# A change to a kernel

A Trainium2 kernel in raw Bass for eight cores. Each change is traced through the code before it is run; then its result is given, and at the end why.

## The inputs

From the reference program:

~~~python
D_MODEL = 1024
BATCH = 8
SEQ = 4096
DEPTH = 2
DEC_BATCH = 8
DEC_SEQ = 16
PAST_LEN = 1024
CHUNK = 64
N_EVEN = (DEPTH + 1) // 2
N_ODD = DEPTH // 2
MIX_W = D_MODEL // 2
PROJ_W = 5 * MIX_W
CONV_A_W = 31
CONV_B_W = 3
HEAD_DIM_C = 64
N_HEADS_C = MIX_W // HEAD_DIM_C
BAND_CHUNKS = 8
ATT_WINDOW = BAND_CHUNKS * CHUNK
BAND = ATT_WINDOW + CHUNK
REL_CLIP = 4 * CHUNK
SGU_CHUNK = 128
SGU_GROUPS = 4
SGU_GDIM = MIX_W // SGU_GROUPS
FFN_HIDDEN = ((8 * D_MODEL // 3 + 255) // 256) * 256
NEG_INF = -1e30
kernel_name = 'hybrid_streaming_conv_band_attn_sgu_step'
def setup_inputs(seed: int = 0) -> dict:
    key = jax.random.key(seed)
    ks = jax.random.split(key, 32)
    att_cache = min(ATT_WINDOW, PAST_LEN)
    def nrm(k, shape, scale):
        return jax.random.normal(k, shape, jnp.float32) * scale
    return {
        'x_prompt': nrm(ks[0], (BATCH, SEQ, D_MODEL), 1.0),
        'x_sample': nrm(ks[1], (DEC_BATCH, DEC_SEQ, D_MODEL), 1.0),
        'cache_conv_a': nrm(ks[2], (N_EVEN, DEC_BATCH, CONV_A_W - 1, MIX_W), 0.5),
        'cache_conv_b': nrm(ks[3], (N_EVEN, DEC_BATCH, CONV_B_W - 1, MIX_W), 0.5),
        'cache_k': nrm(ks[4], (N_ODD, DEC_BATCH, att_cache, N_HEADS_C, HEAD_DIM_C), 1.0),
        'cache_v': nrm(ks[5], (N_ODD, DEC_BATCH, att_cache, N_HEADS_C, HEAD_DIM_C), 1.0),
        'norm_mix_even': 1.0 + nrm(ks[6], (N_EVEN, D_MODEL), 0.1),
        'w_in_even': nrm(ks[7], (N_EVEN, D_MODEL, PROJ_W), D_MODEL ** -0.5),
        'conv_a_w': nrm(ks[8], (N_EVEN, CONV_A_W, MIX_W), CONV_A_W ** -0.5),
        'conv_a_b': nrm(ks[9], (N_EVEN, MIX_W), 0.01),
        'ln_a_g': 1.0 + nrm(ks[10], (N_EVEN, MIX_W), 0.1),
        'ln_a_b': nrm(ks[11], (N_EVEN, MIX_W), 0.01),
        'conv_b_w': nrm(ks[12], (N_EVEN, CONV_B_W, MIX_W), CONV_B_W ** -0.5),
        'w_out_even': nrm(ks[13], (N_EVEN, 2 * MIX_W, D_MODEL), (2 * MIX_W) ** -0.5),
        'norm_mix_odd': 1.0 + nrm(ks[14], (N_ODD, D_MODEL), 0.1),
        'w_in_odd': nrm(ks[15], (N_ODD, D_MODEL, PROJ_W), D_MODEL ** -0.5),
        'q_norm_g': 1.0 + nrm(ks[16], (N_ODD, HEAD_DIM_C), 0.1),
        'k_norm_g': 1.0 + nrm(ks[17], (N_ODD, HEAD_DIM_C), 0.1),
        'rel_bias': nrm(ks[18], (N_ODD, N_HEADS_C, 2 * REL_CLIP + 1), 0.1),
        'sgu_ln_g': 1.0 + nrm(ks[19], (N_ODD, MIX_W), 0.1),
        'sgu_ln_b': nrm(ks[20], (N_ODD, MIX_W), 0.01),
        'sgu_w': nrm(ks[21], (N_ODD, SGU_GROUPS, SGU_CHUNK, SGU_CHUNK), SGU_CHUNK ** -0.5),
        'sgu_b': 1.0 + nrm(ks[22], (N_ODD, SGU_GROUPS, SGU_CHUNK), 0.1),
        'w_out_odd': nrm(ks[23], (N_ODD, 2 * MIX_W, D_MODEL), (2 * MIX_W) ** -0.5),
        'norm_ffn': 1.0 + nrm(ks[24], (DEPTH, D_MODEL), 0.1),
        'w_gate_up': nrm(ks[25], (DEPTH, D_MODEL, 2 * FFN_HIDDEN), D_MODEL ** -0.5),
        'w_down': nrm(ks[26], (DEPTH, FFN_HIDDEN, D_MODEL), FFN_HIDDEN ** -0.5),
    }
~~~

## The kernel

This version passes the check below. Parts that the changes do not touch are left out, as marked.

~~~python
import os
from contextlib import ExitStack
import numpy as np
import concourse.bass as bass
import concourse.mybir as mybir
from concourse.bass_utils import run_bass_kernel_spmd
F32 = mybir.dt.float32
BF16 = mybir.dt.bfloat16
AF = mybir.ActivationFunctionType
ALU = mybir.AluOpType
AXX = mybir.AxisListType.X
D = 1024
TT = 512
SEQ = 4096
NS = 16
NPT = SEQ // TT
NEG = -30000.0
SLOT = 4096
KB = 12
# ... lines 20 to 24 left out
        self.psum = psum
# ... lines 26 to 29 left out
class Sched:
# ... lines 31 to 40 left out
    def tensor(self, name, nbytes, psum=False):
# ... lines 42 to 53 left out
        p0, base = (off // pstep, off % pstep)
# ... lines 55 to 141 left out
        need = {}
# ... lines 143 to 174 left out
    def add(self, eng, fn, rd, wr, cost):
        ids = self.deps(eng, rd, wr)
        w, start = self.waits(eng, ids)
        self.n[eng] += 1
        val = self.n[eng]
        self.t[eng] = start + cost
        ev = len(self.evs)
        self.evs.append((eng, val, start + cost, self.know[eng]))
        self.note(eng, ev, rd, wr)
        self.ops[eng].append((fn, w, eng, 1))
        return ev
    def dma(self, eng, fn, sem, rd, wr, us, issue=0.07, load=False):
        bs = self.batches.setdefault(sem, [])
        ids = self.deps("dma_" + sem, rd, wr)
        if bs and any(self.evs[i][:2] == (sem, len(bs) - 1) for i in self.deps("dma_" + sem, rd, [])):
            bs[-1]["closed"] = True
        extra = []
        if not bs or bs[-1]["closed"]:
            if bs:
                extra.append((sem, len(bs) - 1))
# ... lines 195 to 223 left out
        self.evs.append((sem, k, 0.0, None))
        self.note("dma_" + sem, ev, rd, wr)
        self.ops[eng].append((fn, w, sem, 16))
        return ev
class Seg:
    def __init__(self, reads=(), psum=True, slot=False, flag=None):
        self.reads = [x if isinstance(x, tuple) else (x, 0.0) for x in reads]
        self.psum = psum
        self.slot = slot
        self.flag = [] if flag is None else (list(flag) if isinstance(flag, list) else [flag])
class Thread:
    def __init__(self, name, gen):
        self.name = name
        self.gen = gen
        self.pos = 0
        self.seg = None
        self.done = False
    def step(self, val):
        try:
            self.seg = self.gen.send(val)
        except StopIteration:
            self.done = True
            self.seg = None
def build_program(n_tiles=NPT):
    nc = bass.Bass("TRN2", target_bir_lowering=False)
    S = Sched()
    def din(name, shape):
        return nc.dram_tensor(name, list(shape), F32, kind="ExternalInput").ap()
    def dout(name, shape):
        return nc.dram_tensor(name, list(shape), F32, kind="ExternalOutput").ap()
    xp = din("xp", [NPT, 128, 8, TT]); xs = din("xs", [128, 8, NS])
# ... lines 255 to 257 left out
    rb = din("rb", [8, 513]); slg = din("slg", [512]); slb = din("slb", [512])
    sw = din("sw", [128, 4, 128]); sb = din("sb", [1, 512]); w = din("w", [96, 128, 2048])
    yp = dout("yp", [NPT, 128, 8, TT]); ys = dout("ys", [128, 8, NS])
    cap = dout("cap", [128, 4, 30]); cbp = dout("cbp", [128, 4, 2])
    kp = dout("kp", [128, 4, 512]); vp = dout("vp", [512, 512])
    cas = dout("cas", [128, 4, 30]); cbs = dout("cbs", [128, 4, 2])
    ks = dout("ks", [128, 4, NS]); vs = dout("vs", [NS, 512]); svs = dout("svs", [NS, 512])
    ext_a = nc.dram_tensor("ext_a", [8, 512], F32, kind="Internal")
    ext_b = nc.dram_tensor("ext_b", [8, 128 * 513], F32, kind="Internal")
    S.tensor("ext_a", 4 * 8 * 512)
    S.tensor("ext_b", 64)
    with ExitStack() as es:
        def sb_t(name, shape, dt):
            S.tensor(name, int(np.prod(shape[1:])) * (4 if dt == F32 else 2))
            return es.enter_context(nc.sbuf_tensor(name, list(shape), dt))
        ps = es.enter_context(nc.psum_tensor("ps", [128, 8, 512], F32))
        S.tensor("ps", 16384, True)
        U = [sb_t("U%d" % i, [128, 8192], F32) for i in range(2)]
        xT = [sb_t("xT%d" % i, [128, 8, TT], F32) for i in range(2)]
        hT = [sb_t("hT%d" % i, [128, 8, TT], BF16) for i in range(2)]
        cat2 = [sb_t("cat%d" % i, [128, 4, TT], BF16) for i in range(2)]
        rs = [sb_t("rs%d" % i, [128, TT], F32) for i in range(2)]
        ring = sb_t("ring", [128, 9, 8, 256], BF16)
        kT = sb_t("kT", [128, 4, KB * 128], BF16)
        Vb = sb_t("Vb", [128, KB, 512], BF16)
        convW = sb_t("convW", [128, 128, 32], BF16)
        Tb = sb_t("Tb", [128, 3, 8, 128], BF16)
        ident = sb_t("ident", [128, 128], F32)
        identb = sb_t("identb", [128, 128], BF16)
        o1024 = sb_t("o1024", [128, 128], BF16)
        o512 = sb_t("o512", [128, 128], BF16)
        blk64 = sb_t("blk64", [128, 128], BF16)
        ones1 = sb_t("ones1", [128, 128], BF16)
        vecT = sb_t("vecT", [128, 72], F32)
        wsT = sb_t("wsT", [128, 4, 128], BF16)
        Bt = sb_t("Bt", [128, 4, 128], F32)
        hist_a = sb_t("hist_a", [128, 2, 4, 32], BF16)
        hist_b = sb_t("hist_b", [128, 2, 4, 8], F32)
        tailA = sb_t("tailA", [128, 4, 32], F32)
        eps6 = sb_t("eps6", [128, 8], F32)
        eps5 = sb_t("eps5", [128, 8], F32)
        st6 = sb_t("st6", [128, 3, 4, 16], F32)
        mv = sb_t("mv", [128, 3, 4, 2], F32)
        rsd = sb_t("rsd", [128, 3, 8], F32)
        SM = sb_t("SM", [128, 560], F32)
        def f32v(t, off, *shape):
            n = int(np.prod(shape))
            return shaped(t[:, off // 4:off // 4 + n], shape)
        def bf16v(t, off, *shape):
            n = int(np.prod(shape))
            return shaped(t[:, off // 2:off // 2 + n], shape)
        def shaped(v, shape):
# ... lines 310 to 321 left out
        def pt(ap):
            return not isinstance(ap, (int, float, type(None)))
        def nel(ap):
            n = 1
# ... lines 326 to 331 stand in the diff
                if scale is not None:
                    kw["scale"] = scale
                if bias is not None:
# ... lines 335 to 341 stand in the diff
            return S.add("dve", lambda e: e.tensor_tensor(out=out, in0=in0, in1=in1, op=op), [in0, in1], [out], dcost(in0))
        def stt(out, in0, scalar, in1, op0, op1):
            rd = [in0, in1] + ([scalar] if pt(scalar) else [])
            return S.add("dve", lambda e: e.scalar_tensor_tensor(out=out, in0=in0, scalar=scalar, in1=in1, op0=op0, op1=op1),
                         rd, [out], dcost(in0, 1))
        def ts(out, in0, s1, s2, op0, op1=None, eng="dve"):
            def fn(e):
                if op1 is None:
                    return e.tensor_scalar(out=out, in0=in0, scalar1=s1, scalar2=None, op0=op0)
                return e.tensor_scalar(out=out, in0=in0, scalar1=s1, scalar2=s2, op0=op0, op1=op1)
            rd = [in0] + [x for x in (s1, s2) if pt(x)]
            return S.add(eng, fn, rd, [out], dcost(in0, 1))
        def cp(eng, out, in_):
            if eng == "act":
                return act(out, in_, AF.Copy)
            return S.add(eng, lambda e: e.tensor_copy(out=out, in_=in_), [in_], [out], dcost(in_))
        def memset(eng, out, val):
            return S.add(eng, lambda e: e.memset(out, val), [], [out], 0.1 + nel(out) / 960.0)
        def mm(out, lhsT, rhs, start, stop):
            n = nel(rhs)
            c = max(n / 2400.0, 0.03) * (4 if rhs.dtype == F32 else 1)
            small = lhsT.ap[0][1] <= 64 or nel(lhsT) <= 64
            if small:
                c = c * (0.3 if nel(lhsT) <= 32 else 0.55) + 0.005
            return S.add("pe", lambda e: e.matmul(out, lhsT, rhs, start=start, stop=stop), [lhsT, rhs], [out], c)
        def dma(eng, out, in_, sem, us=0.5, issue=None, load=False):
            if issue is None:
                issue = 0.9 if eng == "pool" else 0.1
            return S.dma(eng, lambda e: e.dma_start(out=out, in_=in_), sem, [in_], [out], us, issue, load)
        pairs_free = [0, 2, 4, 6]
        def p_release(b):
            pairs_free.append(b)
# ... lines 374 to 382 left out
        ring_bufs = list(range(7))
        users = {}
        def load_next():
            while len(loaded) < total and ring_bufs:
                g = len(loaded)
                s = ring_bufs.pop(0)
                nk = slot_k[g % NPS]
                dma("pool", ring[:, s, 0:nk, :], wv[g % NPS][:, 0:nk, :], "ring%d" % s, us=3.7 * nk / 8, load=True)
                loaded.append(s)
# ... lines 392 to 399 left out
        flags = set()
        class Lane:
            pass
        def mklane(i):
# ... lines 404 to 407 left out
            u, ub = U[i], Ub[i]
# ... lines 409 to 411 left out
            L.rep = [bf16v(ub, 12672 + 4160 * c, 4, 520) for c in range(4)]
            L.rep2 = [bf16v(ub, 12672 + 8320 * p, 2, 4, 520) for p in range(2)]
            L.acv = [f32v(u, 8320, 2, 512), f32v(u, 12672, 2, 512)]
            L.xbf = [bf16v(ub, 16832, 2, 512), bf16v(ub, 20992, 2, 512)]
            L.sqc = [bf16v(ub, 18880, 2, 512), bf16v(ub, 23040, 2, 512)]
# ... lines 417 to 436 stand in the diff
                        ("qg", 1), ("kg", 1)):
            VC[name] = row
            row += n
        def ws(L, inp, ks, flag=None, first=True, last=True, bank=None, halves=2):
            reads = [(inp(k), -0.43 * j) for j, k in enumerate(ks)] if L.NT > 64 else [(inp(k), 0.0) for k in ks]
            b, sl = yield Seg(reads, psum=first, slot=True, flag=flag)
            if not first:
                b = bank
            for j, k in enumerate(ks):
                for i in range(2):
                    mm(ps[:, b + i, 0:L.NT], ring[:, sl, k if first and last else j, i * 128:(i + 1) * 128], inp(k),
                       first and j == 0, last and j == len(ks) - 1)
            consume(L)
            return b
        def residual(L, b, p, sq):
            x2 = L.xT[:, 2 * p:2 * p + 2, :]
            tt(x2, ps[:, b:b + 2, 0:L.NT], x2, ALU.add)
# ... lines 454 to 468 stand in the diff
            for p in range(4):
                b = yield from ws(L, inp, [4, 5, 6, 7, 0, 1, 2, 3])
                residual(L, b, p, sq)
        def ffn(L, layer, sq):
            flags.add("late")
            for j in range(11):
                b = yield from ws(L, h_in(L), list(range(8)))
                act(L.stmp, ps[:, b:b + 2, 0:L.NT], AF.Silu)
                p_release(b)
# ... lines 478 to 493 stand in the diff
            for h, src in ((0, xbf), (1, sqc)):
# ... lines 495 to 510 stand in the diff
                        scale=vecT[:, VC["lag"] + c:VC["lag"] + c + 1], bias=vecT[:, VC["lab"] + c:VC["lab"] + c + 1])
        def conv_evac(L, b, p, acv, xbf, sqc):
            for i in range(2):
                c = 2 * p + i
                cabc = vecT[:, VC["cab"] + c:VC["cab"] + c + 1]
# ... lines 516 to 521 stand in the diff
            for i in range(2):
                c = 2 * p + i
                for k in range(3):
                    wk = vecT[:, VC["cbw"] + 4 * k + c:VC["cbw"] + 4 * k + c + 1]
# ... lines 526 to 529 left out
        def lane_l0(L, t):
            inp = h_in(L)
            ha, hb = hist_a[:, (t + 1) % 2, :, :], hist_b[:, (t + 1) % 2, :, :]
            na, nb = hist_a[:, t % 2, :, :], hist_b[:, t % 2, :, :]
            last = t == n_tiles - 1
            def glu(p):
# ... lines 536 to 539 left out
                c2 = slice(2 * p, 2 * p + 2)
# ... lines 541 to 546 left out
                if last:
                    tt(tailA[:, c2, 0:30], ps[:, b:b + 2, 482:512], L.sc[:, :, 482:512], ALU.mult)
                p_release(b)
                cp("dve", na[:, c2, 0:30], L.abuf[:, c2, 512:542])
                flags.add(("ha", t, p))
# ... lines 552 to 558 stand in the diff
                    c = 2 * p + i
                    for r in range(8):
# ... lines 561 to 567 stand in the diff
                p_release(b)
            def hslot(p):
                b = yield from ws(L, inp, list(range(8)), flag=("hb", t - 1, p) if t > 0 else None)
                c2 = slice(2 * p, 2 * p + 2)
                if t > 0:
                    cp("dve", L.z[:, :, 0:2], hb[:, c2, 0:2])
                else:
                    memset("dve", L.z[:, :, 0:2], 0.0)
                tt(L.z[:, :, 2:514], ps[:, b:b + 2, :], L.sc, ALU.mult)
                p_release(b)
                cp("dve", nb[:, c2, 0:2], L.z[:, :, 512:514])
                flags.add(("hb", t, p))
                conv3(L, p, L.z, L.sc)
            def bslot(p):
# ... lines 582 to 618 stand in the diff
            kb0 = 4 * t
            def as_seg():
                b, sl = yield Seg([L.hT[:, k, :] for k in range(8)], slot=True)
                for tb in range(4):
                    for k in range(8):
                        mm(ps[:, b + tb // 2, (tb % 2) * 256:(tb % 2) * 256 + 256], L.hT[:, k, tb * 128:(tb + 1) * 128],
# ... lines 625 to 657 stand in the diff
                cp("act", Vb[:, kb0 % KB:kb0 % KB + 4, h * 256:h * 256 + 256], src)
                if last:
# ... lines 660 to 666 stand in the diff
                    g = 2 * p + i
                    for tb in range(4):
                        mm(ps[:, b + i, tb * 128:(tb + 1) * 128], L.svn[:, tb, g * 128:(g + 1) * 128], wsT[:, g, :], True, True)
                for i in range(2):
                    g = 2 * p + i
                    stt(L.s_sb[:, i, :].rearrange("p (a b) -> p a b", a=4), ps[:, b + i, :].rearrange("p (a b) -> p a b", a=4),
                        vecT[:, VC["slg"] + g:VC["slg"] + g + 1], bcast(Bt[:, g, :], [[0, 4], [1, 128]]), ALU.mult, ALU.add)
                p_release(b)
# ... lines 675 to 680 stand in the diff
            def jbs_of(qb):
                return [jb for jb in range(5) if 4 * t + qb - 4 + jb >= 0]
            def scores(qb):
                q0 = qb * 128
                for ji, jb in enumerate(jbs_of(qb)):
                    k0 = ((4 * t + qb - 4 + jb) % KB) * 128
                    b, _ = yield Seg([L.qT[:, :, q0:q0 + 128], kT[:, :, k0:k0 + 128]], flag=["Tb"] + ([("kv", t - 1)] if t > 0 else []))
# ... lines 688 to 691 left out
                    for c in range(4):
                        for par in range(2):
                            pb = par * 64
                            mm(ps[:, b + par, c * 128:(c + 1) * 128], kT[pb:pb + 64, c, k0:k0 + 128], L.qT[pb:pb + 64, c, q0:q0 + 128],
                               jb < 2, jb < 2 or c == 3)
                    E = L.E[qb % 2][ji]
# ... lines 698 to 701 left out
            def pv(qb):
                jbs = jbs_of(qb)
                Es = L.E[qb % 2][0:len(jbs)]
                b, _ = yield Seg(Es + [Vb[:, (4 * t + qb - 4 + jb) % KB, :] for jb in jbs])
# ... lines 706 to 709 left out
                for c in range(4):
                    for ji, jb in enumerate(jbs):
                        blk = (4 * t + qb - 4 + jb) % KB
                        for par in range(2):
                            h = 2 * c + par
                            mm(ps[64 * par:64 * par + 64, b + 1, c * 128:(c + 1) * 128], Vb[:, blk, h * 64:(h + 1) * 64],
# ... lines 716 to 721 stand in the diff
            yield from scores(0)
            for qb in range(4):
                if qb < 3:
                    yield from scores(qb + 1)
                yield from pv(qb)
        def lane_gen(L, tiles):
# ... lines 728 to 738 stand in the diff
                yield from norm(L, VC["nmo"], L.hT)
                yield from lane_l1(L, t)
                yield from norm(L, VC["nf"] + 8, L.sqU)
                yield from ffn(L, 1, None)
        def mksample():
# ... lines 744 to 747 left out
            def pf(*shape):
                n = int(np.prod(shape)) * 4
                o = SMP[0]
                SMP[0] += n
                return f32v(SM, o, *shape)
            def pb(*shape):
                n = int(np.prod(shape)) * 2
                o = SMP[0]
                SMP[0] += (n + 31) // 32 * 32
                return bf16v(SMb, o, *shape)
            L.xT = pf(8, NS)
            L.rs = pf(NS)
            L.hT = pb(8, NS)
            L.cat2 = pb(4, NS)
            L.qT = pb(4, NS)
# ... lines 763 to 770 stand in the diff
            rbv = ring[:, 7:9, :, :].rearrange("p a b c -> p (a b c)")
            L.stg = f32v(rf, 4096, 512)
            L.sV = bf16v(rbv, 6144, 512)
            L.svn = bf16v(rbv, 7168, 512)
            L.sab = f32v(rf, 0, 4, 48)
# ... lines 776 to 782 left out
            L.cawT = f32v(rf, 6144, 124)
            L.sq = bf16v(rbv, 7168, 8, NS)
            L.hid = bf16v(rbv, 0, 22, NS)
            L.stmp = f32v(rf, 704, 2, NS)
            L.slgB = f32v(rf, 0, 512)
# ... lines 788 to 793 stand in the diff
            dma("sp", L.xT, xs[:, :, :], "sx")
            dma("sp", L.sab[:, :, 0:30], cca[:, :, :], "sst")
            dma("sp", L.sz[:, :, 0:2], ccb[:, :, :], "sst")
            dma("sp", L.cawT, cawt[:, :], "sst")
            sq = L.sq
# ... lines 799 to 801 left out
            inp = h_in(L)
            al = list(range(8))
            for p in range(2):
                c2 = slice(2 * p, 2 * p + 2)
# ... lines 806 to 811 left out
                for i in range(2):
# ... lines 813 to 818 left out
                    dst = L.acv[p][:, i, :]
# ... lines 820 to 846 left out
            dma("sp", L.slgB[0:NT, :], bass.AP(tensor=slg.tensor, offset=0, ap=[[0, NT], [1, 512]]), "sx")
            dma("sp", L.slbB[0:NT, :], bass.AP(tensor=slb.tensor, offset=0, ap=[[0, NT], [1, 512]]), "sx")
# ... lines 849 to 856 left out
            for h in range(2):
                b = yield from as_seg(h == 0, b, h, 0)
                src, dst = ps[0:NT, b + h, 0:256], st6[0:NT, 2, 0, 6 * h:6 * h + 6]
                S.add("dve", lambda e, src=src, dst=dst: e.bn_stats(out=dst, in_=src), [src], [dst], 0.45)
            src, dst = st6[0:NT, 2, 0, 0:12], mv[0:NT, 2, 0, :]
# ... lines 862 to 864 left out
            ts(L.stg[0:NT, :].rearrange("p (a b) -> p a b", a=2), ps[0:NT, b:b + 2, 0:256],
               mv[0:NT, 2, 0, 0:1], rsd[0:NT, 2, 0:1], ALU.subtract, ALU.mult)
            p_release(b)
            cp("act", L.svn[0:NT, :], L.stg[0:NT, :])
            tt(L.stg[0:NT, :], L.stg[0:NT, :], L.slgB[0:NT, :], ALU.mult)
            tt(L.stg[0:NT, :], L.stg[0:NT, :], L.slbB[0:NT, :], ALU.add)
# ... lines 871 to 880 stand in the diff
                b = yield from as_seg(h == 0, b, h, 0)
            cp("act", L.sV[0:NT, :].rearrange("p (a b) -> p a b", a=2), ps[0:NT, b:b + 2, 0:256])
            cp("act", L.stg[0:NT, :].rearrange("p (a b) -> p a b", a=2), ps[0:NT, b:b + 2, 0:256])
            p_release(b)
            dma("sp", vs[:, :], L.stg[0:NT, :], "sst")
            for p in range(2):
                b, _ = yield Seg([L.svn[0:NT, :]], flag="pdone")
# ... lines 888 to 897 left out
            for jb in range(5):
                nk = 128 if jb < 4 else NT
                b, _ = yield Seg([L.qT, L.kT], flag="Tb")
# ... lines 901 to 933 left out
        lanes = [mklane(0), mklane(1)]
        smp = mksample()
        u1, u1b = U[1], Ub[1]
        swT = f32v(u1, 1024, 4, 128)
# ... lines 938 to 953 stand in the diff
        memset("dve", o512[:, :], 1.0 / 512)
        memset("dve", ones1[:, :], 1.0)
        memset("dve", onesf, 1.0)
# ... lines 957 to 976 stand in the diff
                      [swT[:, g, :]], [swm[:, g, :]], 0.4)
            cp("dve", wsT[:, :, :], swm)
            b, _ = yield Seg([swm, sbr[0:1, :]])
            mm(ps[:, b, :], onesf, swm.rearrange("p a b -> p (a b)"), True, True)
            mm(ps[:, b + 1, :], onesf[0:1, :], sbr[0:1, :], True, True)
            cp("dve", Bt[:, :, :], ps[:, b + 1, :].rearrange("p (a b) -> p a b", a=4))
            for g in range(4):
# ... lines 984 to 990 stand in the diff
                    dst = Tb[:, jb, par * 4:(par + 1) * 4, :]
                    S.dma("pool", lambda e, src=src, dst=dst: e.dma_start(out=dst, in_=src), "tb", [ext_b.ap()[0:1, 0:8]], [dst], 2.0, 0.9)
            memset("pool", Tb[64:128, 2, :, 0:64], NEG)
            flags.add("Tb")
        thP = Thread("P", prologue_gen())
        thA = Thread("A", lane_gen(lanes[0], list(range(0, n_tiles, 2))))
        thB = Thread("B", lane_gen(lanes[1], list(range(1, n_tiles, 2))))
# ... lines 998 to 1019 stand in the diff
                if seg.slot and th.pos >= len(loaded):
                    continue
                t = S.ready(seg.reads)
                if seg.slot:
                    t = max(t, S.ready([(ring[:, loaded[th.pos], 0:1, :], 0.0)]))
                b = None
# ... lines 1026 to 1032 stand in the diff
                    rank = 1
                elif th is thS:
                    rank = 2 if th.pos <= min(thA.pos, thB.pos + 1) else 4
                elif thA.done or thB.done:
                    rank = 3
# ... lines 1038 to 1041 left out
            t, rank, th, b = min((c for c in cand if c[0] <= t0 + 0.15), key=lambda c: c[1])
            seg = th.seg
            if seg.psum:
                pairs_free.remove(b)
            th.step((b, loaded[th.pos] if seg.slot else None))
# ... lines 1047 to 1052 stand in the diff
                fin.append((sem, len(bs) - 1))
        for e in ("pe", "act", "dve", "pool"):
            fin.append((e, S.n[e]))
        S.ops["sp"].append((lambda e: e.nop(), fin, None, 0))
# ... lines 1057 to 1060 left out
        for k in S.batches:
            sems[k] = es.enter_context(nc.semaphore("d_" + k))
        with nc.Block() as block:
            waited = {e: set() for e in ENG}
            for eng in ENG:
                for fn, waits, sig, inc in S.ops[eng]:
                    for ch, val in waits:
                        if ch in waited:
                            waited[ch].add(val)
            rank_of = {e: {v: i + 1 for i, v in enumerate(sorted(waited[e]))} for e in ENG}
            def emit(handle, eng):
                seen = {}
                n = 0
                for fn, waits, sig, inc in S.ops[eng]:
# ... lines 1075 to 1115 left out
    def put(m, c0, k0=0, nk=8):
# ... lines 1117 to 1120 left out
    for layer in range(2):
# ... lines 1122 to 1174 left out
~~~

## The check

Each version is built for the chip and then run in the instruction-level simulator with its race detector on. The run must end, and the outputs must be finite and agree with the reference within bounds. A version can fail by a data race, a semaphore race, a deadlock, NaN or inf, wrong values, a read of memory that it has not written, or a refusal by the build. The simulator fills memory that was never written with NaN and refuses most reads of bytes that still belong to an earlier tile.

## Change 1, to the kernel above

~~~diff
--- before.py
+++ after.py
@@ -326,6 +326,8 @@
             for st, cnt in ap.ap[1:]:
                 n *= cnt
             return n
+        TABLE = {AF.Exp: 0, AF.Ln: 0, AF.Silu: 1, AF.Sigmoid: 2}
+        state = {"table": None}
         def act(out, in_, func, scale=None, bias=None):
             def fn(e):
                 kw = {}
@@ -335,7 +337,12 @@
                     kw["bias"] = bias
                 return e.activation(out=out, in_=in_, func=func, **kw)
             rd = [in_] + [x for x in (scale, bias) if pt(x)]
-            return S.add("act", fn, rd, [out], 0.19 + nel(out) * 0.000833 + 0.09 * (len(rd) - 1))
+            cost = 0.19 + nel(out) * 0.000833 + 0.09 * (len(rd) - 1)
+            table = TABLE.get(func)
+            if table is not None and table != state["table"]:
+                state["table"] = table
+                cost += 1.28
+            return S.add("act", fn, rd, [out], cost)
         def dcost(ap, n=0):
             return 0.16 + nel(ap) / 960.0 + 0.06 * n
         def tt(out, in0, in1, op):
@@ -417,20 +424,28 @@
             L.aout = bf16v(ub, 16832, 4, 512)
             L.tmp = f32v(u, 29312, 512)
             L.hid = bf16v(ub, 0, 22, 512)
+            L.yst = [f32v(u, 22528, 2, 512), f32v(u, 26624, 2, 512)]
+            L.x3 = hT[i].bitcast(F32)[:, 0:4, :].rearrange("p a b -> p (a b)").rearrange("p (a b) -> p a b", a=2)
+            L.sqx = [cat2[i][:, 0:2, :], cat2[i][:, 2:4, :], hT[i][:, 4:6, :], hT[i][:, 6:8, :]]
             L.stmp = f32v(u, 22528, 2, 512)
             L.sqU = bf16v(ub, 0, 8, 512)
             L.qT = bf16v(ub, 0, 4, 512)
             L.svn = bf16v(ub, 4096, 4, 512)
             L.s_sb = f32v(u, 8192, 2, 512)
-            L.rsn = f32v(u, 12288, 2, 512)
-            L.sqt = bf16v(ub, 16384, 2, 512)
+            L.rsn = [f32v(u, 12288, 2, 512), f32v(u, 24576, 2, 512)]
+            L.sqt = [bf16v(ub, 16384, 2, 512), bf16v(ub, 18432, 2, 512)]
             L.rden = f32v(u, 18432, 512)
+            L.svr = f32v(u, 20480, 4, 512)
+            L.qg = [f32v(u, 28672, 2, 512), f32v(u, 20480, 2, 512)]
             L.E = [[bf16v(ub, o + 2048 * j, 1024) for j in range(5)] for o in (20480, 4096)]
-            L.kf = f32v(u, 20480, 2, 512)
             L.vst = f32v(u, 28672, 4, 256)
             return L
+        def spawn(gen):
+            th = Thread("side", gen)
+            threads.append(th)
+            th.step(None)
         def load_x(L, t, p):
-            dma("sp", L.xT[:, 2 * p:2 * p + 2, :], xp[t, :, 2 * p:2 * p + 2, :], "x%d_%d" % (L.i, p), us=2.5)
+            dma("sp", L.xT[:, 2 * p:2 * p + 2, :], xp[t, :, 2 * p:2 * p + 2, :], "x%d_%d" % (L.i, p), us=4.0)
         VC = {}
         row = 0
         for name, n in (("nme", 8), ("nmo", 8), ("nf", 16), ("cab", 4), ("lag", 4), ("lab", 4), ("cbw", 12), ("slg", 4), ("slb", 4),
@@ -454,15 +469,29 @@
             p_release(b)
             if sq is not None:
                 act(sq[:, 2 * p:2 * p + 2, :], x2, AF.Square)
-        def norm(L, gcol, sq):
-            b, _ = yield Seg([(sq[:, c, :], -0.2 * c) for c in range(8)], flag="pdone" if L.i == 1 else None)
+        def norm_stats(L, sq):
+            b, _ = yield Seg([(sq(c), -0.2 * c) for c in range(8)], flag="pdone" if L.i == 1 else None)
             for c in range(8):
-                mm(ps[:, b, 0:L.NT], o1024[:, :], sq[:, c, :], c == 0, c == 7)
+                mm(ps[:, b, 0:L.NT], o1024[:, :], sq(c), c == 0, c == 7)
             act(L.rs[:, :], ps[:, b, 0:L.NT], AF.Ln, bias=eps6[:, 0:1])
             act(L.rs[:, :], L.rs[:, :], AF.Exp, scale=-0.5)
             p_release(b)
+        def norm_apply(L, gcol):
+            yield Seg([L.rs[:, :], L.xT[:, :, :]], psum=False)
             for c in range(8):
                 stt(L.hT[:, c, :], L.rs[:, :], vecT[:, gcol + c:gcol + c + 1], L.xT[:, c, :], ALU.mult, ALU.mult)
+        def norm(L, gcol, sq):
+            yield from norm_stats(L, lambda c: sq[:, c, :])
+            yield from norm_apply(L, gcol)
+        def xnorm(L, t, first):
+            if not first:
+                yield Seg([L.x3], psum=False)
+                act(L.sqx[3], L.x3, AF.Square)
+            for p in range(4 if first else 3):
+                yield Seg([L.xT[:, 2 * p:2 * p + 2, :]], psum=False, flag=("xl", t, p))
+                act(L.sqx[p], L.xT[:, 2 * p:2 * p + 2, :], AF.Square)
+            yield from norm_stats(L, lambda c: L.sqx[c // 2][:, c % 2, :])
+            flags.add(("ns", t))
         def h_in(L):
             return lambda k: L.hT[:, k, :]
         def outproj(L, inp, sq):
@@ -478,16 +507,23 @@
                 b = yield from ws(L, h_in(L), list(range(8)))
                 tt(L.hid[:, 2 * j:2 * j + 2, :], ps[:, b:b + 2, 0:L.NT], L.stmp, ALU.mult)
                 p_release(b)
+            if layer == 1 and not L.smp and L.next is not None:
+                dma("sp", L.x3, xp[L.next, :, 6:8, :], "x%d_3" % L.i, us=4.0)
+                spawn(xnorm(L, L.next, False))
             for p in range(4):
                 b = None
                 for si, (k0, nk) in enumerate(((0, 8), (8, 7), (15, 7))):
                     b = yield from ws(L, lambda k: L.hid[:, k, :], list(range(k0, k0 + nk)), first=si == 0, last=si == 2, bank=b)
-                residual(L, b, p, sq)
                 if layer == 1 and not L.smp:
-                    c2 = slice(2 * p, 2 * p + 2)
-                    dma("sp", yp[L.t, :, c2, :], L.xT[:, c2, :], "y%d_%d" % (L.i, p), us=2.5)
-                    if p > 0 and L.next is not None:
-                        load_x(L, L.next, p - 1)
+                    x2 = L.xT[:, 2 * p:2 * p + 2, :]
+                    tt(L.yst[p % 2], ps[:, b:b + 2, :], x2, ALU.add)
+                    p_release(b)
+                    dma("sp", yp[L.t, :, 2 * p:2 * p + 2, :], L.yst[p % 2], "y%d_%d" % (L.i, p), us=3.5)
+                    if p < 3 and L.next is not None:
+                        load_x(L, L.next, p)
+                        flags.add(("xl", L.next, p))
+                else:
+                    residual(L, b, p, sq)
         def ln_conv(L, acv, xbf, sqc, aout, tmp):
             NT = L.NT
             b, _ = yield Seg([x[:, i, :] for x in xbf + sqc for i in range(2)])
@@ -495,16 +531,21 @@
                 for c in range(4):
                     mm(ps[:, b + h, 0:NT], o512[:, :], src[c // 2][:, c % 2, :], c == 0, c == 3)
             act(tmp, ps[:, b, 0:NT], AF.Square)
+            yield Seg([tmp], psum=False)
             stt(tmp, ps[:, b + 1, 0:NT], 1.0, tmp, ALU.mult, ALU.subtract)
             for p in range(2):
                 mean = bcast(ps[:, b, 0:NT], [[0, 2], [1, NT]])
                 tt(acv[p], acv[p], mean, ALU.subtract)
+            yield Seg([tmp], psum=False)
             act(L.rs[:, :], tmp, AF.Ln, bias=eps5[:, 0:1])
             act(L.rs[:, :], L.rs[:, :], AF.Exp, scale=-0.5)
             p_release(b)
             rs2 = bcast(L.rs[:, :], [[0, 2], [1, NT]])
+            yield Seg([L.rs[:, :]], psum=False)
             for p in range(2):
                 tt(acv[p], acv[p], rs2, ALU.mult)
+            for p in range(2):
+                yield Seg([acv[p]], psum=False)
                 for i in range(2):
                     c = 2 * p + i
                     act(aout[:, c, :], acv[p][:, i, :], AF.Silu,
@@ -516,6 +557,7 @@
                 act(acv[p][:, i, :], ps[:, b + i, 0:L.NT], AF.Identity, bias=cabc)
                 act(sqc[p][:, i, :], ps[:, b + i, 0:L.NT], AF.Square, bias=cabc)
             p_release(b)
+            yield Seg([acv[p]], psum=False)
             cp("dve", xbf[p], acv[p])
         def conv3(L, p, z, sc):
             NT = L.NT
@@ -552,7 +594,7 @@
                 for s in range(4):
                     for j in range(4):
                         dma("sp", L.rep2[p][32 * s:32 * s + 32, :, j, :], L.abuf[32 * j:32 * j + 32, c2, 8 * s:8 * s + 520],
-                            "rep%d_%d" % (L.i, p), us=0.2)
+                            "rep%d_%d" % (L.i, p), us=2.5)
             def conv(p):
                 b, _ = yield Seg([L.rep2[p].rearrange("p a b c -> p (a b c)")], flag="convW")
                 for i in range(2):
@@ -561,7 +603,7 @@
                         for j in range(4):
                             mm(ps[32 * j:32 * j + 32, b + i, :], convW[:, (c * 4 + j) * 8 + r, :], L.rep[c][:, j, r:r + 512],
                                r == 0, r == 7)
-                conv_evac(L, b, p, L.acv, L.xbf, L.sqc)
+                yield from conv_evac(L, b, p, L.acv, L.xbf, L.sqc)
             def cslot():
                 b = yield from ws(L, inp, list(range(8)))
                 act(L.sc, ps[:, b:b + 2, :], AF.Copy)
@@ -582,37 +624,45 @@
                 b = yield from ws(L, inp, list(range(8)))
                 tt(L.cat2[:, 2 * p:2 * p + 2, :], ps[:, b:b + 2, :], L.sc, ALU.mult)
                 p_release(b)
+            def conv_side():
+                yield from conv(0)
+                yield from conv(1)
+                yield from ln_conv(L, L.acv, L.xbf, L.sqc, L.aout, L.tmp)
+                flags.add(("aout", t))
             yield from glu(0)
             yield from glu(1)
-            yield from cslot()
-            yield from conv(0)
-            yield from hslot(0)
-            yield from bslot(0)
-            yield from conv(1)
-            yield from cslot()
-            yield from ln_conv(L, L.acv, L.xbf, L.sqc, L.aout, L.tmp)
-            yield from hslot(1)
-            yield from bslot(1)
+            spawn(conv_side())
+            for p in range(2):
+                yield from cslot()
+                yield from hslot(p)
+                yield from bslot(p)
             if last:
                 dma("sp", cap[:, :, :], tailA[:, :, 0:30], "outa")
                 dma("sp", cbp[:, :, :], nb[:, :, 0:2], "outb")
+            yield Seg(psum=False, flag=("aout", t))
             yield from outproj(L, lambda k: L.aout[:, k, :] if k < 4 else L.cat2[:, k - 4, :], L.hT)
-        def headnorm(L, b, g, out, rsn, sqt, kf=None):
+        def headnorm(L, b, g, out, qg, sqt, rsn, tag, kf=None, dst=None):
             NT = L.NT
             act(sqt, ps[:, b:b + 2, 0:NT], AF.Square)
-            b2, _ = yield Seg([sqt])
-            for i in range(2):
-                mm(ps[:, b2 + i, 0:NT], blk64[:, :], sqt[:, i, :], True, True)
-            act(rsn, ps[:, b2:b2 + 2, 0:NT], AF.Ln, bias=eps6[:, 0:1])
-            p_release(b2)
-            act(rsn, rsn, AF.Exp, scale=-0.5)
-            gv = vecT[:, VC[g]:VC[g] + 1]
-            if kf is None:
-                stt(out, ps[:, b:b + 2, 0:NT], gv, rsn, ALU.mult, ALU.mult)
-            else:
-                stt(kf, ps[:, b:b + 2, 0:NT], gv, rsn, ALU.mult, ALU.mult)
-                cp("dve", out, kf)
+            ts(qg, ps[:, b:b + 2, 0:NT], vecT[:, VC[g]:VC[g] + 1], None, ALU.mult)
             p_release(b)
+            def side():
+                b2, _ = yield Seg([sqt])
+                for i in range(2):
+                    mm(ps[:, b2 + i, 0:NT], blk64[:, :], sqt[:, i, :], True, True)
+                act(rsn, ps[:, b2:b2 + 2, 0:NT], AF.Ln, bias=eps6[:, 0:1])
+                p_release(b2)
+                act(rsn, rsn, AF.Exp, scale=-0.5)
+                yield Seg([rsn, qg], psum=False)
+                if kf is None:
+                    tt(out, qg, rsn, ALU.mult)
+                else:
+                    tt(kf, qg, rsn, ALU.mult)
+                    cp("dve", out, kf)
+                    if dst is not None:
+                        dma("sp", dst, kf, "outk", us=3)
+                flags.add(tag)
+            spawn(side())
         def lane_l1(L, t):
             inp = h_in(L)
             last = t == n_tiles - 1
@@ -625,33 +675,35 @@
                            ring[:, sl, k, :], k == 0, k == 7)
                 consume(L)
                 return b
-            bs = []
             for h in range(2):
                 b = yield from as_seg()
-                bs.append(b)
+                act(L.svr[:, :, h * 256:h * 256 + 256], ps[:, b:b + 2, :].rearrange("p a b -> p (a b)").rearrange("p (a b) -> p a b", a=4),
+                    AF.Copy)
+                p_release(b)
+            def sv_side():
+                yield Seg([L.svr], psum=False)
                 for tb in range(4):
-                    src = ps[:, b + tb // 2, (tb % 2) * 256:(tb % 2) * 256 + 256]
-                    dst = st6[:, L.i, tb, 6 * h:6 * h + 6]
-                    S.add("dve", lambda e, src=src, dst=dst: e.bn_stats(out=dst, in_=src), [src], [dst], 0.45)
-            for tb in range(4):
-                src, dst = st6[:, L.i, tb, 0:12], mv[:, L.i, tb, :]
-                S.add("dve", lambda e, src=src, dst=dst: e.bn_aggr(out=dst, in_=src), [src], [dst], 0.18)
-            act(rsd[:, L.i, 0:4], mv[:, L.i, :, 1], AF.Ln, bias=eps5[:, 0:1])
-            act(rsd[:, L.i, 0:4], rsd[:, L.i, 0:4], AF.Exp, scale=-0.5)
-            for h in range(2):
+                    src, dst = L.svr[:, tb, :], st6[:, L.i, tb, 0:6]
+                    S.add("dve", lambda e, src=src, dst=dst: e.bn_stats(out=dst, in_=src), [src], [dst], 0.7)
                 for tb in range(4):
-                    ts(L.svn[:, tb, h * 256:h * 256 + 256], ps[:, bs[h] + tb // 2, (tb % 2) * 256:(tb % 2) * 256 + 256],
-                       mv[:, L.i, tb, 0:1], rsd[:, L.i, tb:tb + 1], ALU.subtract, ALU.mult)
-                p_release(bs[h])
-            for p in range(2):
-                b = yield from ws(L, inp, list(range(8)))
-                yield from headnorm(L, b, "qg", L.qT[:, 2 * p:2 * p + 2, :], L.rsn, L.sqt)
+                    src, dst = st6[:, L.i, tb, 0:6], mv[:, L.i, tb, :]
+                    S.add("dve", lambda e, src=src, dst=dst: e.bn_aggr(out=dst, in_=src), [src], [dst], 0.18)
+                yield Seg([mv[:, L.i, :, :]], psum=False)
+                act(rsd[:, L.i, 0:4], mv[:, L.i, :, 1], AF.Ln, bias=eps5[:, 0:1])
+                act(rsd[:, L.i, 0:4], rsd[:, L.i, 0:4], AF.Exp, scale=-0.5)
+                yield Seg([rsd[:, L.i, 0:4]], psum=False)
+                for tb in range(4):
+                    ts(L.svn[:, tb, :], L.svr[:, tb, :], mv[:, L.i, tb, 0:1], rsd[:, L.i, tb:tb + 1], ALU.subtract, ALU.mult)
+                flags.add(("svn", t))
+            spawn(sv_side())
             k0 = (kb0 % KB) * 128
             for p in range(2):
-                b = yield from ws(L, inp, list(range(8)))
-                yield from headnorm(L, b, "kg", kT[:, 2 * p:2 * p + 2, k0:k0 + 512], L.rsn, L.sqt, L.kf if last else None)
-                if last:
-                    dma("sp", kp[:, 2 * p:2 * p + 2, :], L.kf, "outk", us=3)
+                b = yield from ws(L, inp, list(range(8)), flag=("svn", t) if p == 1 else None)
+                headnorm(L, b, "qg", L.qT[:, 2 * p:2 * p + 2, :], L.qg[p], L.sqt[p], L.rsn[p], ("q", t, p))
+            for p in range(2):
+                b = yield from ws(L, inp, list(range(8)), flag=("q", t, p))
+                headnorm(L, b, "kg", kT[:, 2 * p:2 * p + 2, k0:k0 + 512], L.qg[p], L.sqt[p], L.rsn[p], ("k", t, p),
+                         L.qg[p] if last else None, kp[:, 2 * p:2 * p + 2, :] if last else None)
             for h in range(2):
                 b = yield from as_seg()
                 src = ps[:, b:b + 2, :].rearrange("p a b -> p (a b)").rearrange("p (a b) -> p a b", a=4)
@@ -660,7 +712,7 @@
                     cp("dve", L.vst, src)
                     dma("sp", vp.rearrange("(a p) n -> p a n", p=128)[:, :, h * 256:(h + 1) * 256], L.vst, "outv", us=3)
                 p_release(b)
-            flags.add(("kv", t))
+            flags.add(("v", t))
             for p in range(2):
                 b, _ = yield Seg([L.svn], flag="pdone")
                 for i in range(2):
@@ -675,6 +727,8 @@
                 b = yield from ws(L, inp, list(range(8)))
                 tt(L.cat2[:, 2 * p:2 * p + 2, :], ps[:, b:b + 2, :], L.s_sb, ALU.mult)
                 p_release(b)
+            yield Seg(psum=False, flag=[("q", t, 0), ("q", t, 1), ("k", t, 0), ("k", t, 1)])
+            flags.add(("kv", t))
             yield from attention(L, t)
             yield from outproj(L, lambda k: L.hT[:, k, :] if k < 4 else L.cat2[:, k - 4, :], L.sqU)
         def attention(L, t):
@@ -716,6 +770,7 @@
                                Es[ji][:, par * 512 + c * 128:par * 512 + (c + 1) * 128], ji == 0, ji == n - 1)
                 act(L.rden, ps[:, b, :], AF.Ln)
                 act(L.rden, L.rden, AF.Exp, scale=-1.0)
+                yield Seg([L.rden], psum=False)
                 tt(L.hT[:, 0:4, qb * 128:(qb + 1) * 128], ps[:, b + 1, :].rearrange("p (a b) -> p a b", a=4),
                    L.rden.rearrange("p (a b) -> p a b", a=4), ALU.mult)
                 p_release(b)
@@ -728,11 +783,14 @@
             for n, t in enumerate(tiles):
                 L.next = tiles[n + 1] if n + 1 < len(tiles) else None
                 L.t = t
-                if n > 0:
-                    load_x(L, t, 3)
-                for p in range(4):
-                    act(L.hT[:, 2 * p:2 * p + 2, :], L.xT[:, 2 * p:2 * p + 2, :], AF.Square)
-                yield from norm(L, VC["nme"], L.hT)
+                if n == 0:
+                    for p in range(4):
+                        flags.add(("xl", t, p))
+                    yield from xnorm(L, t, True)
+                else:
+                    yield Seg(psum=False, flag=("ns", t))
+                    act(L.xT[:, 6:8, :], L.x3, AF.Copy)
+                yield from norm_apply(L, VC["nme"])
                 yield from lane_l0(L, t)
                 yield from norm(L, VC["nf"], L.hT)
                 yield from ffn(L, 0, L.hT)
@@ -763,8 +821,8 @@
             L.kT = pb(4, NS)
             L.kf = pf(4, NS)
             L.s_sb = pf(2, NS)
-            L.rsn = pf(2, NS)
-            L.sqt = pb(2, NS)
+            rsn0 = pf(2, NS)
+            sqt0 = pb(2, NS)
             L.aout = pb(4, NS)
             assert SMP[0] <= 2240, SMP[0]
             rf = ringf[:, 7:9, :, :].rearrange("p a b c -> p (a b c)")
@@ -788,6 +846,9 @@
             L.slbB = f32v(rf, 2048, 512)
             L.E = [bf16v(rbv, 256 * j, 128) for j in range(5)]
             L.rden = f32v(rf, 1280, 4 * NS)
+            L.qg = [f32v(rf, 1536, 2, NS), f32v(rf, 1664, 2, NS)]
+            L.sqt = [sqt0, bf16v(rbv, 1792, 2, NS)]
+            L.rsn = [rsn0, f32v(rf, 1856, 2, NS)]
             return L
         def sample_gen(L):
             NT = NS
@@ -871,10 +932,11 @@
             dma("sp", svs[:, :], L.stg[0:NT, :], "sst")
             for p in range(2):
                 b = yield from ws(L, inp, al)
-                yield from headnorm(L, b, "qg", L.qT[:, 2 * p:2 * p + 2, :], L.rsn, L.sqt)
+                headnorm(L, b, "qg", L.qT[:, 2 * p:2 * p + 2, :], L.qg[p], L.sqt[p], L.rsn[p], ("sq", p))
             for p in range(2):
-                b = yield from ws(L, inp, al)
-                yield from headnorm(L, b, "kg", L.kT[:, 2 * p:2 * p + 2, :], L.rsn, L.sqt, L.kf[:, 2 * p:2 * p + 2, :])
+                b = yield from ws(L, inp, al, flag=("sq", p))
+                headnorm(L, b, "kg", L.kT[:, 2 * p:2 * p + 2, :], L.qg[p], L.sqt[p], L.rsn[p], ("sk", p), L.kf[:, 2 * p:2 * p + 2, :])
+            yield Seg(psum=False, flag=[("sk", 0), ("sk", 1)])
             dma("sp", ks[:, :, :], L.kf, "soutk")
             b = None
             for h in range(2):
@@ -938,16 +1000,15 @@
         swm = f32v(u1, 3072, 4, 128)
         onesf = f32v(u1, 5120, 128)
         sbr = f32v(u1, 5632, 512)
-        rbx = f32v(u1, 7680, 512)
-        rbe = f32v(u1, 9728, 512)
+        rbe = Vb.bitcast(F32)[:, 4:6, :].rearrange("p a b -> p (a b)")
         m32 = f32v(u1, 11776, 32)
         cawP = f32v(u1, 12288, 128)
-        for p in range(4):
-            load_x(lanes[0], 0, p)
+        def first_x(L, t):
+            for p in range(4):
+                c2 = slice(2 * p, 2 * p + 2)
+                dma("pool", L.xT[:, c2, :], xp[t, :, c2, :], "xi%d_%d" % (L.i, p), us=2.7, load=True)
+        first_x(lanes[0], 0)
         dma("sp", vecT[:, :], vec[:, :], "cst")
-        memset("pool", ident[:, :], 1.0)
-        S.add("pool", lambda e: e.affine_select(out=ident[:, :], in_=ident[:, :], pattern=[[-1, 128]], compare_op=ALU.is_equal,
-                                                fill=0.0, base=0, channel_multiplier=1), [ident[:, :]], [ident[:, :]], 0.4)
         memset("dve", o1024[:, :], 1.0 / 1024)
         memset("dve", eps6[:, :], 1e-6)
         memset("dve", eps5[:, :], 1e-5)
@@ -957,20 +1018,18 @@
         memset("dve", blk64[:, :], 0.0)
         memset("dve", blk64[0:64, 0:64], 1.0 / 64)
         memset("dve", blk64[64:128, 64:128], 1.0 / 64)
-        cp("dve", identb[:, :], ident[:, :])
         def prologue_gen():
-            yield Seg([cawP], psum=False)
+            memset("pool", ident[:, :], 1.0)
+            S.add("pool", lambda e: e.affine_select(out=ident[:, :], in_=ident[:, :], pattern=[[-1, 128]], compare_op=ALU.is_equal,
+                                                    fill=0.0, base=0, channel_multiplier=1), [ident[:, :]], [ident[:, :]], 0.4)
+            yield Seg([cawP, ident[:, :]], psum=False)
+            cp("dve", identb[:, :], ident[:, :])
             tt(m32, ident[:, 0:32], ident[:, 32:64], ALU.add)
             tt(m32, m32, ident[:, 64:96], ALU.add)
             tt(m32, m32, ident[:, 96:128], ALU.add)
             tt(convW[:, :, :], bcast(m32, [[0, 128], [1, 32]]), bcast(cawP, [[1, 128], [0, 32]]), ALU.mult)
             flags.add("convW")
-            ts(rbe[0:8, 0:384], rbx[0:8, 0:384], rbx[0:8, 383:384], 8.0, ALU.subtract, ALU.mult)
-            memset("dve", rbe[0:8, 384:512], 0.0)
-            dma("sp", ext_a.ap()[:, :], rbe[0:8, :], "ex")
-            S.dma("sp", lambda e: e.dma_start(out=bass.AP(tensor=ext_b, offset=0, ap=[[128 * 513, 8], [513, 128], [1, 512]]),
-                                              in_=bass.AP(tensor=ext_a, offset=0, ap=[[512, 8], [0, 128], [1, 512]])),
-                  "ex", [ext_a.ap()[:, :]], [ext_b.ap()[0:1, 0:8]], 20.0)
+            yield Seg([swT], psum=False)
             for g in range(4):
                 S.add("pool", lambda e, g=g: e.affine_select(out=swm[:, g, :], in_=swT[:, g, :], pattern=[[1, 128]],
                                                              compare_op=ALU.is_ge, fill=0.0, base=0, channel_multiplier=-1),
@@ -984,7 +1043,16 @@
                 stt(Bt[:, g, :], ps[:, b, g * 128:(g + 1) * 128], vecT[:, VC["slb"] + g:VC["slb"] + g + 1], Bt[:, g, :], ALU.mult, ALU.add)
             p_release(b)
             flags.add("pdone")
-            yield Seg([wsT[:, :, :]], psum=False, flag="late")
+            yield Seg(psum=False, flag="late")
+            dma("sp", rbe[0:8, 0:384], rb[:, 129:513], "cst3")
+            yield Seg([rbe[0:8, 0:384]], psum=False)
+            ts(rbe[0:8, 0:384], rbe[0:8, 0:384], rbe[0:8, 383:384], 8.0, ALU.subtract, ALU.mult)
+            memset("dve", rbe[0:8, 384:512], 0.0)
+            dma("sp", ext_a.ap()[:, :], rbe[0:8, :], "ex")
+            S.dma("sp", lambda e: e.dma_start(out=bass.AP(tensor=ext_b, offset=0, ap=[[128 * 513, 8], [513, 128], [1, 512]]),
+                                              in_=bass.AP(tensor=ext_a, offset=0, ap=[[512, 8], [0, 128], [1, 512]])),
+                  "ex", [ext_a.ap()[:, :]], [ext_b.ap()[0:1, 0:8]], 25.0)
+            yield Seg([ext_b.ap()[0:1, 0:8]], psum=False)
             for jb in range(3):
                 for par in range(2):
                     src = bass.AP(tensor=ext_b, offset=par * 128 * 513 + 127 + (2 - jb) * 128, ap=[[512, 128], [2 * 128 * 513, 4], [1, 128]])
@@ -998,22 +1066,23 @@
         thS = Thread("S", sample_gen(smp))
         lanes[0].th, lanes[1].th, smp.th = thA, thB, thS
         threads = [thP, thA, thB, thS]
+        ring_bufs[:] = [0, 1, 2]
         load_next()
-        for th in (thA, thS):
+        first_x(lanes[1], 1)
+        ring_bufs.extend([3, 4, 5, 6])
+        for th in (thS, thP):
             th.step(None)
         dma("sp", cawP, cawp[:, :], "cst1")
         dma("sp", swT, sw[:, :, :], "cst2")
         dma("sp", sbr[0:1, :], sb[:, :], "cst2")
-        dma("sp", rbx[0:8, 0:384], rb[:, 129:513], "cst2")
-        for p in range(4):
-            load_x(lanes[1], 1, p)
-        for th in (thP, thB):
+        load_next()
+        for th in (thA, thB):
             th.step(None)
-        while not all(th.done for th in threads):
+        while threads:
             cand = []
             for th in threads:
                 seg = th.seg
-                if seg is None or any(f not in flags for f in seg.flag):
+                if any(f not in flags for f in seg.flag):
                     continue
                 if seg.psum and not pairs_free:
                     continue
@@ -1026,7 +1095,8 @@
                 if seg.psum:
                     b = p_pick()
                     t = max(t, S.free_at(ps[:, b:b + 2, :]))
-                t = max(t, S.t["pe"])
+                if seg.psum or seg.slot:
+                    t = max(t, S.t["pe"])
                 if th is thP:
                     rank = 0
                 elif not seg.slot:
@@ -1047,6 +1117,7 @@
             if th is thS and th.done:
                 ring_bufs.extend([7, 8])
                 load_next()
+            threads[:] = [x for x in threads if not x.done]
         fin = []
         for sem, bs in S.batches.items():
             if not sem.startswith("ring"):
~~~

### Trace

1. The diff in order.
   - `act`: a cost for table switches, timing model only.
   - Lane views: `yst`, `x3`, `sqx`, two `rsn` and `sqt`, `svr`, `qg`. `kf` goes.
   - `spawn` adds side threads.
   - `norm` splits in two; `xnorm` is new.
   - `ffn` layer 1: output staged in `yst`, next x prefetched.
   - `ln_conv` and `conv_evac` gain yields; the convolution moves to a side thread.
   - `headnorm` finishes in a side thread, under tags.
   - `lane_l1`: `svr` copy, `sv_side`, flags; `kv` is flagged later.
   - `pv` gains a yield; `lane_gen` waits for `ns`.
   - Sample: second buffers and flags.
   - Prologue: `rbe` in `Vb`, `cst3`, first x through pool.
   - Main loop: `while threads`, and finished threads are removed.

2. What orders accesses? `S.add` and `S.dma` derive waits from byte ranges in emission order. A hardware race therefore most likely needs an untracked view; the new views are slices and bitcasts of registered tensors. The live danger is logical: a thread emits an overwrite before a suspended thread emits its read. Each pair of co-live threads needs a flag, disjoint bytes, or an order of segments that emits the read before the overwrite.

3. x prefetch. `hT` has 8 chunks of 1024 B. `x3` is chunks 0..3 (4096 B), `sqx[2]` chunks 4,5, `sqx[3]` chunks 6,7, and `sqx[0..1]` is `cat2`. The `x3` DMA is emitted after the eleven gate/up pairs, the last readers of `hT`. Down projections read `hid` at 0..22528. `yst` covers 22528..26624 and 26624..30720, above it. `load_x(L, L.next, p)` follows the `tt` that read that `xT` pair, and `("xl", ...)` is added after the load. Pair 3 is never loaded into `xT`; it is copied from `x3` after `ns`, before `norm_apply` overwrites `hT`. `L.rs` has no other writer in that span. On the first tile all four `xl` flags are set and pair 3 is squared from `xT`. The last tile has `L.next` None and starts no side. This closes.

4. Convolution side. `rep2[0]` is 12672..20992 and `rep2[1]` 20992..29312. Both replications are emitted in `glu` before `spawn(conv_side())`. `conv(0)` reads `rep[0..1]`, then writes `acv[0]` (8320..12416), `xbf[0]` and `sqc[0]` (16832..20928). `conv(1)` reads from 20992 up and then writes `acv[1]` over the spent `rep[0]`. `aout` replaces `xbf[0]` and `sqc[0]` only after the statistics matmuls. The `("aout", t)` flag holds `outproj`. The offsets of `sc`, `z` and `abuf` are in left-out lines, as is whether the sample calls `conv_evac`, now a generator. The printed sample fragment writes through its own `dst = L.acv[p][:, i, :]`. Nothing printed shows a fault.

5. Layer 1 map: `qT` 0..4096, `svn` 4096..8192, `s_sb` 8192..12288, `rsn[0]` 12288..16384, `sqt` 16384..20480, `svr` 20480..28672, `qg[0]` 28672..32768, `qg[1]` 20480..24576, `rsn[1]` 24576..28672. Does q pair 1 destroy `svr`? Its slot waits for `("svn", t)`, set after the four `ts` reads. Does k pair p destroy q's buffers? It waits for `("q", t, p)`. Attention's `E` and `rden` overlap `qg`, `sqt` and `svn`, but all four q and k flags precede it. `bn_stats` takes 512 elements per row and gives 6 numbers; `bn_aggr` then reads 0:6, consistent.

6. The last tile (t=7, lane B): `vst` is 28672..32768, exactly `qg[0]`, and the V segment has no k flag. Could `cp("dve", L.vst, src)` come before the side's `tt(kf, qg, rsn)` for k pair 0? Take k0's matmuls to end at E. The square is ready near E+1.2, so k1 may go first, to E+3.4. The side's matmuls follow (rank 1), to about E+3.85, and Ln and Exp finish near E+6. With lane B's slots back to back, V could be chosen at E+3.85 and clobber `qg[0]`, giving a wrong `kp`.

7. Does the other lane fill that gap? Lane A runs tile 6 on the same weight stream, and ring slots bound the distance between lanes. If one A slot (3.4 us) follows k0, the side's first segment precedes k1, k1 takes 3.4 us, and a further A slot puts V past the final multiply. A's attention segments have rank 1 and also go before B's slots. The rank rule between A and B is in left-out lines, so this ordering rests on modelled times and is not closed by a flag. It stays a possible F on one tile.

8. K/V ring. Tile t overwrites blocks of tile t-3. Tile t-2, which reads those, is in the same lane and finished. The other lane's t-1 reads only t-2 and t-1. Flagging `kv` later only delays readers, and it waits for both k sides. This closes.

9. PSUM pairs and build-time deadlock. Four pairs exist. `ln_conv` and `pv` hold one across yields that need no pair. `headnorm` releases its first before asking for the second. Down projections hold one per lane. Three long holders leave one pair for sides. The `q`, `k` and `svn` flags are each set by a side thread that needs only pairs or emitted work. `spawn` appends during a step, not during the scan of `threads`; every remaining thread has a segment, and finished ones are filtered.

10. Sample views: `rden` 1280..1536, `qg` 1536..1792, `sqt[1]` 1792..1856, `rsn[1]` 1856..1984. `slgB` 0..2048 was read before q starts. `E` ends at 1280. k waits for `sq`, and V waits for both `sk`. This closes.

11. Prologue. `rbe` is `Vb` blocks 4 and 5, first needed by tile 1's V. P has rank 0 and finishes with `rbe` soon after `late`, set at the start of an ffn, long before that V. Tile 0's attention reads blocks 0..3. `ident` is written before `m32` reads it, and `cst3` is a separate batch. Lane B's first `xnorm` touches `cat2` and `hT`; its statistics wait for `pdone`, so `swT` and its neighbours in `U[1]` survive. Pool DMA of fp32 to SBUF is legal.

12. Weighing. No certain fault appears. The riskiest new access is the reuse of `qg[0]` by `vst` on the last tile, held off only by modelled time and the other lane's work. The next riskiest, `svr` under `qg[1]`, is closed by `flag=("svn", t) if p == 1 else None`. The forecast is a narrow pass, with wrong values as the alternative.

Verdict before the run: it passes the check (chance of passing: 60 in 100).

### Result

The version passed the check. It also gave the right result on a Trainium2 chip.

## Why change 1 passed

A near version was refused by the build:

~~~text
AssertionError: ran out of SBUF while allocating tensor SM (dt.float32[128, 1088]); need 4352B, have 2624B (base=226720, top=229344)
  line 1182, in kernel: _CACHE[NPT] = build_program(NPT)
  line 302, in build_program: SM = sb_t("SM", [128, 560 + 16 + 512], F32)
  line 272, in sb_t: return es.enter_context(nc.sbuf_tensor(name, list(shape), dt))
~~~

From that version to this one (the hunks that bear on the fault; 7 others are left out):

~~~diff
--- before.py
+++ after.py
@@ -300,5 +300,5 @@
         mv = sb_t("mv", [128, 3, 4, 2], F32)
         rsd = sb_t("rsd", [128, 3, 8], F32)
-        SM = sb_t("SM", [128, 560 + 16 + 512], F32)
+        SM = sb_t("SM", [128, 560], F32)
         def f32v(t, off, *shape):
             n = int(np.prod(shape))
@@ -433,5 +433,5 @@
             L.svn = bf16v(ub, 4096, 4, 512)
             L.s_sb = f32v(u, 8192, 2, 512)
-            L.rsn = f32v(u, 12288, 2, 512)
+            L.rsn = [f32v(u, 12288, 2, 512), f32v(u, 24576, 2, 512)]
             L.sqt = [bf16v(ub, 16384, 2, 512), bf16v(ub, 18432, 2, 512)]
             L.rden = f32v(u, 18432, 512)
@@ -1000,5 +1001,5 @@
         onesf = f32v(u1, 5120, 128)
         sbr = f32v(u1, 5632, 512)
-        rbe = f32v(SM, 2304, 512)
+        rbe = Vb.bitcast(F32)[:, 4:6, :].rearrange("p a b -> p (a b)")
         m32 = f32v(u1, 11776, 32)
         cawP = f32v(u1, 12288, 128)
~~~

The change delays the bias-table setup until `late`, when lane B may already be using `U[1]`. `rbe` therefore needs 2048 bytes elsewhere.

The near version put it at `f32v(SM, 2304, 512)`, ending at byte 4352, and grew `SM` to 1088 floats. The message says 4352B were needed, with base 226720 and top 229344, so 2624B were free. That rule comes from the message. With `[128, 560]`, `SM` takes 2240B and 384B remain.

The line that keeps both space and data right is `rbe = Vb.bitcast(F32)[:, 4:6, :]...`. Two `Vb` blocks of 1024B hold exactly 512 floats, with no new allocation. Tile 0 writes and reads only blocks 0 to 3. Tile 1's V copy is the first to need blocks 4 and 5, and it comes after lane B's whole layer 0. Thread P emits its reads of `rbe` soon after `late`, and the `[in_], [out]` lists give the later overwrite its dependency.

The second `rsn`, at 24576..28672, lies inside `svr`. It is written only after q pair 1's slot, which waits for `("svn", t)`. The near version had one `rsn`. Its build stopped at `SM`, so whether sharing `rsn` would fail is not run.

The trace in hindsight. The forecast was right. Step 11 decided the placement of `rbe`, and step 5 closed `svr` under `qg[1]` and `rsn[1]`. The trace formed no SBUF total and did not note that `SM` has only 384B to spare, the limit the near version crossed.

Step 6's doubt is real in the code: the V segment has no flag for k pair 0, and `vst` shares 28672..32768 with `qg[0]`. The passing version still has this. The pass shows that the order emitted in this build did not spoil `kp`; other schedules are not run. Step 7 rested on left-out rank lines. Step 4 left open the offsets of `sc`, `z` and `abuf` and the sample's use of `conv_evac`; the correct outputs settle these for this build.

To carry over. When late setup work moves its scratch out of a buffer that another thread now uses, check that the new home fits the bytes left in SBUF, and that its last read is emitted before the owner's first write.
